# A change to a kernel

A Trainium2 kernel in raw Bass. Each change is traced through the code before it is run; then its result is given, and at the end why.

## The inputs

From the reference program:

~~~python
D_MODEL = 1024
BATCH = 1
SEQ = 2048
DEPTH = 2
CTX_LEN = 256
GRID_W = 64
N_MIXERS = 2
HGRN_HEADS = 8
HGRN_HEAD_DIM = D_MODEL // HGRN_HEADS
HGRN_WIDTH = HGRN_HEADS * HGRN_HEAD_DIM
CHUNK = 64
POOL_WINDOWS = (2, 4, 8, 16)
POOL_WIDTH = D_MODEL
POOL_GROUPS = len(POOL_WINDOWS)
POOL_GROUP_DIM = POOL_WIDTH // POOL_GROUPS
N_HGRN_LAYERS = (DEPTH + 1) // 2
N_POOL_LAYERS = DEPTH // 2
EPS = 1e-6
kernel_name = 'hybrid_hgrn2_pool_prefix_dit'
_drawn_inputs = setup_inputs
def setup_inputs(seed: int = 0) -> dict:
    key = jax.random.key(seed)
    ks = jax.random.split(key, 18)
    d, e, g = D_MODEL, HGRN_WIDTH, POOL_GROUP_DIM
    n = jax.random.normal
    return {
        'x': n(ks[0], (BATCH, SEQ, d), jnp.float32),
        'c': n(ks[1], (BATCH, d), jnp.float32),
        'ctx': n(ks[2], (BATCH, CTX_LEN, d), jnp.float32),
        'c_ctx': n(ks[3], (d,), jnp.float32),
        'ada_w': n(ks[4], (DEPTH, d, 3 * d), jnp.float32) * (0.5 * d ** -0.5),
        'ada_b': n(ks[5], (DEPTH, 3 * d), jnp.float32) * 0.02,
        'norm_w': 1.0 + 0.05 * n(ks[6], (DEPTH, d), jnp.float32),
        'hgrn_w_in': n(ks[7], (N_HGRN_LAYERS, d, 5 * e), jnp.float32) * d ** -0.5,
        'hgrn_lb_logits': 0.1 * n(ks[8], (N_HGRN_LAYERS, 2, e), jnp.float32),
        'hgrn_gnorm_w': 1.0 + 0.05 * n(ks[9], (N_HGRN_LAYERS, e), jnp.float32),
        'hgrn_w_out': n(ks[10], (N_HGRN_LAYERS, e, d), jnp.float32) * e ** -0.5,
        'pool_w_in': n(ks[11], (N_POOL_LAYERS, d, 2 * POOL_WIDTH), jnp.float32) * d ** -0.5,
        'pool_w_grp': n(ks[12], (N_POOL_LAYERS, POOL_GROUPS, g, g), jnp.float32) * g ** -0.5,
        'pool_scale': 1.0 + 0.05 * n(ks[13], (N_POOL_LAYERS, POOL_WIDTH), jnp.float32),
        'pool_w_out': n(ks[14], (N_POOL_LAYERS, POOL_WIDTH, d), jnp.float32) * POOL_WIDTH ** -0.5,
        'final_norm_w': 1.0 + 0.05 * n(ks[15], (d,), jnp.float32),
    }
def setup_inputs(seed=0):
    import zlib
    import numpy as np
    out = dict(_drawn_inputs(seed))
    spreads = {}
    factors = {'ctx': 8.0,
     'c_ctx': 8.0,
     'norm_w': 3.191,
     'hgrn_lb_logits': 8.0,
     'hgrn_gnorm_w': 5.732,
     'pool_scale': 6.186}
    for name, (base, spread) in spreads.items():
        noise = np.random.default_rng([zlib.crc32(name.encode()), seed]).standard_normal(out[name].shape)
        drawn = base * np.exp(spread * noise) if base else spread * noise
        out[name] = __import__('jax').numpy.asarray(drawn.astype(out[name].dtype))
    for name, factor in factors.items():
        out[name] = (out[name] * factor).astype(out[name].dtype)
    return out
~~~

## The kernel

This version passes the check below. Parts that the changes do not touch are left out, as marked.

~~~python
import concourse.bass as bass
from concourse import mybir
from contextlib import ExitStack
FP32 = mybir.dt.float32
FP32R = mybir.dt.float32r
BF16 = mybir.dt.bfloat16
U8 = mybir.dt.uint8
ALU = mybir.AluOpType
ACT = mybir.ActivationFunctionType
P = 128
D = 1024
KT = D // P
SEQ = 2048
CTX = 256
NCOL = CTX + SEQ
BLK = 512
NBLK = SEQ // BLK
HEADS = 8
CHUNK = 64
GRID_W = 64
WINDOWS = (2, 4, 8, 16)
EPS = 1e-6
CLAMP = 2.0 ** 60
R_ADAB, R_NORM, R_GN, R_LB, R_PS, R_C, R_CC, R_ALL = 0, 48, 64, 72, 88, 96, 104, 112
GROUPS = ([("v", "c")] + [("v", b) for b in range(NBLK)] + [("q", b) for b in range(NBLK)]
# ... lines 26 to 28 left out
NG = len(GROUPS)
SLICES = ["v", "q", "f", "b", "z"]
W_COL = {"f": 0, "b": 1, "v": 2, "q": 3, "z": 4}
NS = len(SLICES)
NHALF = 2 * NS
F0 = 9
X0 = 5
NV = 5
NX = NG - X0
NF = 10
NA = 8
LAST_OF = {k: max(i for i, g in enumerate(GROUPS) if g[0] == k) for k in SLICES}
assert NG == 23 and NX == 18
NLATE = 16
LCOL = 4 * D // NLATE
def late_pieces(st, first, top):
    if first:
        n = 4 if st == 9 else 3
        seen = range(3 * (st - 5), 3 * (st - 5) + n) if 5 <= st <= 9 else range(0)
        return seen[:1] if top else seen[1:]
    i = 2 * (st - 1) - (1 if top else 0)
    return range(i, i + 1) if 0 <= i < NLATE else range(0)
def late_sum_at(st, first):
    return {10: 0, 11: 1}.get(st) if first else {7: 0, 10: 1}.get(st)
LATE_ADD = 16
LATE_OUT = 19
def width(blk):
    return CTX if blk == "c" else BLK
def first_col(blk):
    return 0 if blk == "c" else CTX + blk * BLK
def chain_steps(fi):
    return sum(4 if i in (0, 5) else 8 for i in range(fi + 1))
NCHAIN = chain_steps(NF - 1)
AHEAD = 14
WO_ACT = (2, 3, 6, 7)
KEY_EARLY = 3
EXP_EARLY = range(F0 + 1, F0 + 5)
def lat(fi):
    return None if fi in (0, 5) else (fi - 1 if fi < 5 else fi - 2)
CUTS = {0: [(0, 2), (0, 3)], 5: [(0, 4), (0, 5)], 9: [(0, 6), (0, 7)],
        14: [(0, 8), (0, 9)], 19: [(1, 0), (1, 1)]}
RING = 4
def hybrid_kernel(nc, x, ctx, ada_w, ada_late, vecs, w_in, w_out, pool_w_in, pool_w_grp, pool_w_out,
                  final_w, ident_in, mask_in, inv_in, out):
    x1_d = nc.dram_tensor("x1_scratch", (SEQ, D), FP32, kind="Internal").ap()
    gt_d = nc.dram_tensor("gated_scratch", (D, SEQ), FP32, kind="Internal").ap()
    gy_d = nc.dram_tensor("pooled_scratch", (D, SEQ), FP32, kind="Internal").ap()
    gate_d = nc.dram_tensor("gate_scratch", (32, P), FP32, kind="Internal").ap()
    es = ExitStack()
    with es:
# ... lines 79 to 94 left out
        def sem(name):
            return es.enter_context(nc.semaphore(name))
        bank = [es.enter_context(nc.psum_tensor(f"bank{i}", [P, BLK], FP32)) for i in range(8)]
        PJ0, PJ1, TB, AB, U0, U1, OB, MB = range(8)
        MROW = (U0, OB, MB, PJ1)
# ... lines 100 to 200 left out
        def og_tile(which, layer, i):
            if layer == 0 and i < 2:
                return og_early[i][which]
            return {"raw": og, "hi": og_hi, "lo": og_lo, "bf": og_bf}[which][:, i % 2, :, :]
# ... lines 205 to 215 left out
        def wo_raw(layer, k):
            if layer == 0:
                return wo_raw0[:, k, :]
            return wo_raw1a[:, k, :] if k < 4 else wo_raw1b[:, k - 4, :]
        def slot0(n):
            return hf1_at + (n + 1) * 2 * D * 4
        cursor[0] = w_at
        py = place("py", [P, 2, 2, NBLK, BLK], FP32)
# ... lines 224 to 229 left out
        wgrp = place("wgrp", [P, 2, 2, 2 * P], FP32)
        assert cursor[0] <= slot0(0)
        cursor[0] = slot0(0)
        pw_raw = place("pw_raw", [P, 2, 4, P], FP32)
        pxa = place("pxa", [P, 2, BLK], FP32)
        assert cursor[0] == slot0(1)
        pw_hi_a = place("pw_hi_a", [P, 2, 4, P], FP32R)
        pxb = place("pxb", [P, 2, BLK], FP32)
        assert cursor[0] == slot0(2)
        pw_lo_a = place("pw_lo_a", [P, 2, 4, P], FP32R)
        upad = place("upad", [P, 2, 8, 80], FP32)
        dd = place("dd", [P, 2, 8, 80], FP32)
        def pw(which, m):
            a, b = {"hi": (pw_hi_a, pw_hi_b), "lo": (pw_lo_a, pw_lo_b), "bf": (pw_bf_a, pw_bf_b)}[which]
            return a[:, m, :, :] if m < 2 else b[:, m - 2, :, :]
        s = {}
        for n in """const_in vec_in set_pe set_act set_dve mod_done mrow_act mrow_dve tr_done
                    hf_ready h_ready w_cut w_part proj_done proj_read v_tr v_ready clamped ln1p sg_ready
                    k_ready lf_ready scanned centred e1_ready e_ready gates_x small x_done kt_tr kt_ready a_done
                    a_masked a_summed u_done w_step q2_ready o_done o_read sq_ready o_tr rs_ln rs_ready og_mul og_ready
                    late_acc wo_act late_mm late_sum late_tr late_row gate_out gate_in ohi_ready olo_ready obf_ready
                    obf0_ready yg_ready wo_cut wo_ready y_done x1_ready nrm_act xn_ready tr1_done hf1_ready
                    h1_ready pw_cut pw_part pl_chain p_ready y_mm y_read pclamped pln1p psg_ready gy_ready inv_in
                    fw_in zero_done fin_act head_vec c1_chain xn0 gy_mul0 h1_hi_ready y_left x_left last_act last_fw fin_right cv_ready qp_ready h_mod""".split():
            s[n] = sem(n)
        for n, slots in (("ada_in", KT), ("late_in", 2), ("x_in", 8), ("raw_in", 2), ("og_out", NBLK), ("ot_in", 2), ("xr_in", 3),
                         ("x1_out", 3), ("praw_in", 2), ("wgrp_in", 2), ("gy_out", 2 * NBLK), ("wo_in", 4), ("out_done", 3)):
            for i in range(slots):
                s[f"{n}{i}"] = sem(f"{n}{i}")
        block = es.enter_context(nc.Block())
        def need(e, name, per, h, c):
            v = h * per + c
            if not isinstance(v, int) or v > 0:
                e.wait_ge(s[name], v)
        def wait_weights(e, layer, k):
            if layer == 1:
                e.wait_ge(s["wo_act"], len(WO_ACT) + k + 1)
            elif k in WO_ACT:
                e.wait_ge(s["wo_act"], WO_ACT.index(k) + 1)
            else:
                e.wait_ge(s["wo_cut"], k + 1 - sum(i < k for i in WO_ACT))
        def heads(e, body):
            for h in range(HEADS):
                body(h, h == 0, h == HEADS - 1)
        NT0 = NCOL // P
        NTL = SEQ // P
        GT0 = [(0, 2)] + [(2 + 4 * b, 4) for b in range(NBLK)]
        def load_x0(sp, t):
            if t >= 8:
                g = next(i for i, (a, n) in enumerate(GT0) if a <= t - 8 < a + n)
                sp.wait_ge(s["tr_done"], KT * (g + 1))
            src = ctx[t * P:(t + 1) * P, :] if t < 2 else x[(t - 2) * P:(t - 1) * P, :]
            sp.dma_start(xt0[:, t % 8, :], src).then_inc(s[f"x_in{t % 8}"], 16)
        def out_bank(layer, i):
            return PJ0 if (i + layer) % 2 == 0 else OB
        def tile_of(i):
            return 4 * (NBLK - 1 - i // 4) + i % 4
        def bf_ready(e, layer, i):
            if i == 0:
                e.wait_ge(s["obf0_ready"], layer + 1)
            else:
                e.wait_ge(s["obf_ready"], (NTL - 1) * layer + i)
        def load_gated(sp, layer, i):
            n, t = NTL * layer + i, tile_of(i)
            if i >= 2:
                sp.wait_ge(s["olo_ready"], n - 1)
                bf_ready(sp, layer, i - 2)
            if i % 4 == 0:
                b = t // 4
                if layer == 0:
                    sp.wait_ge(s[f"og_out{b}"], 16 * HEADS)
                else:
                    for par in range(2):
                        sp.wait_ge(s[f"gy_out{NBLK * par + b}"], 16 * 2 * 2)
            src = (gt_d, gy_d)[layer]
            sp.dma_start(og_tile("raw", layer, i),
                         src[:, t * P:(t + 1) * P].rearrange("(k p) n -> p k n", p=P)).then_inc(s[f"ot_in{i % 2}"], 16)
        def store_gy(sp, g):
            for n in range(2 * NBLK):
                if g == 3 and n == 2 * NBLK - 1:
                    sp.wait_ge(s["proj_done"], HEADS * NG + 64)
                    sp.dma_start(gateb[:, :], gate_d[3 * KT:4 * KT, :].rearrange("(a k) n -> a (k n)", a=1)
                                 .to_broadcast([P, D])).then_inc(s["gate_in"], 16)
                    sp.dma_start(fwb[:, :], final_w.to_broadcast([P, D])).then_inc(s["fw_in"], 16)
                sp.wait_ge(s["gy_ready"], 2 * NBLK * g + n + 1)
                if g == 3 and n == 2 * NBLK - 1:
                    load_gated(sp, 1, 1)
                row = g * 2 * P + (n // NBLK) * P
                b = NBLK - 1 - n % NBLK
                sp.dma_start(gy_d[row:row + P, b * BLK:(b + 1) * BLK],
                             py[:, g % 2, n // NBLK, b, :]).then_inc(s[f"gy_out{NBLK * (g % 2) + b}"], 16)
                if g == 3 and n == NBLK:
                    sp.wait_ge(s["pw_cut"], 32)
                    load_gated(sp, 1, 0)
                    sp.wait_ge(s["proj_done"], HEADS * NG + 61)
                    for j in range(2, 4):
                        sp.dma_start(wo_raw1b[:, 2 * j - 4:2 * j - 2, :],
                                     pool_w_out.rearrange("(k p) n -> p k n", p=P)[:, 2 * j:2 * j + 2, :]
                                     ).then_inc(s[f"wo_in{j}"], 16)
                    t = tile_of(0)
                    sp.wait_ge(s["p_ready"], 33)
                    sp.dma_start(xr[:, 0, :], x1_d[t * P:(t + 1) * P, :]).then_inc(s["xr_in0"], 16)
        def store_out(sp, i):
            sp.wait_ge(s["fin_act"], i + 1)
            t = tile_of(i)
            if i < NTL - 1:
                sp.dma_start(out[t * P:(t + 1) * P, :], xr[:, i % 3, :]).then_inc(s[f"out_done{i % 3}"], 16)
            else:
                sp.dma_start(out[t * P:(t + 1) * P, 0:BLK], xr[:, i % 3, 0:BLK]).then_inc(s["out_done0"], 16)
                sp.wait_ge(s["fin_right"], 1)
                sp.dma_start(out[t * P:(t + 1) * P, BLK:D], xr[:, i % 3, BLK:D]).then_inc(s["out_done0"], 16)
        def ppool_free(act, g, n):
            act.wait_ge(s["p_ready"], 1 + g * 8 + max(n - 1, 0))
        def gy_free(act, g, n):
            if n >= 2:
                act.wait_ge(s["gy_ready"], g * 8 + n - 1)
        rms_n = [0]
        def rms(act, src, junk, row, t):
            act.activation(junk, src, ACT.Square, accum_out=ssq[:, row, t:t + 1]).then_inc(s["nrm_act"], 1)
            rms_n[0] += 1
            act.wait_ge(s["nrm_act"], rms_n[0])
            act.activation(rstd[:, row, t:t + 1], ssq[:, row, t:t + 1], ACT.Ln, scale=1.0 / D,
                           bias=eps[:, 0:1]).then_inc(s["nrm_act"], 1)
            rms_n[0] += 1
            act.wait_ge(s["nrm_act"], rms_n[0])
            act.activation(rstd[:, row, t:t + 1], rstd[:, row, t:t + 1], ACT.Exp, scale=-0.5
                           ).then_inc(s["nrm_act"], 1)
            rms_n[0] += 1
        def token_stats(act, t):
            act.wait_ge(s[f"x_in{t % 8}"], 16 * (t // 8 + 1))
            rms(act, xt0[:, t % 8, :], junk0[:, :], 0, t)
        def stats_behind(g, k):
            if g == 0:
                return GT0[1][0] + 3 if k == 2 else None
            if g + 1 == len(GT0) or k % 2:
                return None
            return GT0[g + 1][0] + k // 2
        def token_pair(act, t):
            for i in (t, t + 1):
                act.wait_ge(s[f"x_in{i % 8}"], 16 * (i // 8 + 1))
                act.activation(junk0[:, :], xt0[:, i % 8, :], ACT.Square, accum_out=ssq[:, 0, i:i + 1]
                               ).then_inc(s["nrm_act"], 1)
                act.wait_ge(s["nrm_act"], 3 * t + i - t + 1)
            act.activation(rstd[:, 0, t:t + 2], ssq[:, 0, t:t + 2], ACT.Ln, scale=1.0 / D,
                           bias=eps[:, 0:1]).then_inc(s["nrm_act"], 2)
            act.wait_ge(s["nrm_act"], 3 * t + 4)
            act.activation(rstd[:, 0, t:t + 2], rstd[:, 0, t:t + 2], ACT.Exp, scale=-0.5
                           ).then_inc(s["nrm_act"], 2)
            rms_n[0] += 6
        def modulate_first(act, g):
            w = GT0[g][1] * P
            for k in range(KT):
                n = KT * g + k
                act.wait_ge(s["tr_done"], n + 1)
                if n >= 2:
                    act.wait_ge(s["hf_ready"], n - 1)
                row = 1 if g == 0 else 0
                act.activation(hf0[:, n % 2, 0:w], bank[(AB, U1)[n % 2]][:, 0:w], ACT.Identity,
                               scale=gmul[:, row, k:k + 1], bias=gadd[:, row, k:k + 1]).then_inc(s["h_mod"], 1)
                if stats_behind(g, k) is not None:
                    token_stats(act, stats_behind(g, k))
        @block.sync
        def _(sp):
            sp.dma_start(vrow[:, :], vecs).then_inc(s["vec_in"], 16)
            sp.dma_start(ident[:, :], ident_in).then_inc(s["const_in"], 16)
            sp.dma_start(maskf[:, :, :], mask_in).then_inc(s["const_in"], 16)
            def load_half(h, m):
                need(sp, "w_cut", NHALF, h, m - 1)
                sp.dma_start(w_raw[:, m % 2, :, :].rearrange("p k n -> p (k n)"),
                             w_in[bass.ds(h, 1), m, :, :].rearrange("a p n -> (a p) n")).then_inc(s[f"raw_in{m % 2}"], 16)
            for k in range(KT):
                sp.dma_start(ada_sb[:, k, :, :], ada_w[0, k * P:(k + 1) * P, 0:2 * D].rearrange("p (a n) -> p a n", a=2)
                             ).then_inc(s[f"ada_in{k}"], 16)
            for t in range(2):
                load_x0(sp, t)
            load_half(0, 0)
            load_half(0, 1)
            for t in range(2, 8):
                load_x0(sp, t)
            def load_late(h, i):
                need(sp, "late_acc", NLATE, h, i - 1)
                sp.dma_start(ada1[i % 2][:, :], ada_late[i % KT, bass.ds(h * 2 + i // KT, 1), :, :].rearrange("a p n -> (a p) n")
                             ).then_inc(s[f"late_in{i % 2}"], 16)
            def head(h, first, last):
                for st in range(NG):
# ... lines 415 to 429 left out
            for j in range(4):
                sp.dma_start(wo_raw0[:, 2 * j:2 * j + 2, :],
                             w_out[2 * j * P:2 * (j + 1) * P, :].rearrange("(k p) n -> p k n", p=P)
                             ).then_inc(s[f"wo_in{j}"], 16)
            load_gated(sp, 0, 0)
            sp.wait_ge(s["proj_done"], (HEADS - 1) * NG + 22)
            load_gated(sp, 0, 1)
            sp.wait_ge(s["x_done"], NX * HEADS)
            sp.wait_ge(s["o_done"], NA * HEADS)
# ... lines 439 to 442 left out
            for i in range(NTL):
                if 0 < i < NTL - 1:
                    load_gated(sp, 0, i + 1)
                t = tile_of(i)
                if i >= 3:
# ... lines 448 to 451 left out
            def load_slices(g, ms):
                for m in ms:
                    n = 8 * g + m
                    if n >= 2:
                        sp.wait_ge(s["pw_cut"], n - 1)
                    sl, half = m // 2, m % 2
                    col = (0 if sl < 2 else D) + g * 2 * P + (sl % 2) * P
                    sp.dma_start(pw_raw[:, n % 2, :, :],
                                 pw_v[:, 4 * half:4 * half + 4, col:col + P]).then_inc(s[f"praw_in{n % 2}"], 16)
# ... lines 461 to 481 left out
            for i in range(NTL):
                if 0 < i < NTL - 1:
                    load_gated(sp, 1, i + 1)
                t = tile_of(i)
                if i >= 3:
# ... lines 487 to 538 left out
            def round_gated(layer):
                for i in range(1, NTL):
                    n = NTL * layer + i
                    pool.wait_ge(s[f"ot_in{i % 2}"], 16 * (n // 2 + 1))
                    if i >= 2:
                        pool.wait_ge(s["y_done"], n - 1)
                    if n == 2:
                        pool.wait_ge(s["og_ready"], NBLK * HEADS)
                    pool.tensor_copy(og_tile("bf", layer, i), og_tile("raw", layer, i)).then_inc(s["obf_ready"], 1)
# ... lines 548 to 577 left out
        def _(act):
            act.preload_act_table_set("natural_log_exp_and_others")
            sa = [0]
            def step(ins):
                sa[0] += 1
                ins.then_inc(s["set_act"], 1)
                act.wait_ge(s["set_act"], sa[0])
# ... lines 585 to 600 left out
            def gate_exp(h, st):
                xi = st - X0
                w = width(GROUPS[st][1])
                need(act, "proj_done", NG, h, st + 1)
                need(act, "x_done", NX, h, xi - 1)
                act.activation(xa[:, xi % 2, 0:w], bank[PJ0 + (h * NG + st) % 2][:, 0:w], ACT.Exp, scale=-1.0
                               ).then_inc(s["proj_read"], 1)
            def key_copy(h, fi):
                if 0 <= fi < NF:
                    n = 2 if fi in (0, 5) else 4
                    need(act, "kt_tr", NF, h, fi + 1)
                    need(act, "u_done", NF, h, fi - 1)
                    if fi == 0:
                        need(act, "late_acc", NLATE, h, NLATE)
                    if fi == 1:
                        need(act, "late_mm", 2, h, 2)
                    act.activation(k_tok[:, fi % 2, 0:n, :],
                                   bank[TB][:, 0:n * P].rearrange("p (a b) -> p a b", b=P),
                                   ACT.Copy).then_inc(s["kt_ready"], 1)
            def head(h, first, last):
                for st in range(NG):
# ... lines 622 to 639 left out
                    if last and st == NG - 1:
                        round_tile(0, 0)
                        round_tile(0, 1)
                        round_weights(0, WO_ACT[:2])
                    if X0 <= st < NG:
# ... lines 645 to 655 left out
                            fi = st - F0
                            o = 0 if kind == "f" else 2
                            if fi == 0:
                                need(act, "head_vec", 2, h, 1)
                                need(act, "v_tr", NV, h, NV)
                            need(act, "sg_ready", NX, h, xi + 1)
                            act.activation(xb[:, p, 0:w], xa[:, p, 0:w], ACT.Ln, scale=hv[:, o + 1:o + 2],
                                           bias=hv[:, o:o + 1]).then_inc(s["lf_ready"], 1)
                            need(act, "kt_tr", NF, h, fi - 2)
                            if fi >= 4:
                                need(act, "a_done", NA, h, sum(lat(i) is not None for i in range(fi - 2)))
                            act.activation(kp[:, fi % 3, 0:w], xa[:, p, 0:w], ACT.Identity,
                                           scale=hv[:, 6 + o // 2:7 + o // 2], bias=hv[:, o + 1:o + 2]
                                           ).then_inc(s["k_ready"], 1)
                    if st + 1 in EXP_EARLY:
                        gate_exp(h, st + 1)
                    if st - (F0 + 2) >= KEY_EARLY:
                        key_copy(h, st - (F0 + 2))
                    fi = st - F0
                    if 0 <= fi < NF:
                        p = (fi + 4) % 2
                        fwd = fi < 5
                        n = 4 if fi in (0, 5) else 8
                        bc = xb[:, p, 0:n * CHUNK].rearrange("p (c t) -> p c t", t=CHUNK)
                        need(act, "scanned", NF, h, fi + 1)
                        need(act, "cv_ready", NF, h, fi)
                        mid = bc[:, :, CHUNK // 2 - 1] if fwd else bc[:, ::-1, CHUNK // 2]
                        act.activation(em[:, 0:n], mid, ACT.Exp).then_inc(s["small"], 1)
                        need(act, "centred", NF, h, fi + 1)
                        need(act, "small", NF, h, fi + 1)
                        act.activation(xb[:, p, 0:n * CHUNK], xa[:, p, 0:n * CHUNK], ACT.Exp).then_inc(s["e1_ready"], 1)
                        act.activation(xa[:, p, 0:n * CHUNK], xa[:, p, 0:n * CHUNK], ACT.Exp, scale=-1.0
                                       ).then_inc(s["e_ready"], 1)
                    if last and st == NG - 1:
                        round_weights(0, WO_ACT[2:])
                    if last and st == 21:
                        act.wait_ge(s["late_row"], 1)
                        act.dma_start(gate_d, grow[:, :]).then_inc(s["gate_out"], 16)
                    fi = st - (F0 + 4)
                    if 1 <= fi < 5:
                        b = GROUPS[F0 + fi][1]
                        need(act, "o_done", NA, h, fi)
                        need(act, f"og_out{b}", 16, h, 0)
                        act.activation(o_t[:, b, :], bank[OB][:, :], ACT.Copy).then_inc(s["o_read"], 1)
                    if st in (0, 2) and not first:
                        store_gated(act, h, -2 if st == 0 else -1)
                    if st >= F0 + 12:
                        store_gated(act, h, st - (F0 + 12))
                    bi = st - (F0 + 10)
                    if 0 <= bi < NBLK:
                        b = NBLK - 1 - bi
                        need(act, "o_read", NA, h, 4 + bi + 1)
                        for j in range(4):
                            if j >= 2:
                                need(act, "sq_ready", 4 * NBLK, h, 4 * bi + j - 1)
                            act.activation(junkh[:, j % 2, :], o_t[:, b, j * P:(j + 1) * P], ACT.Square,
                                           accum_out=hss[:, j:j + 1]).then_inc(s["sq_ready"], 1)
                        need(act, "sq_ready", 4 * NBLK, h, 4 * (bi + 1))
                        need(act, "og_mul", NBLK, h, bi)
                        act.activation(hrs[:, :], hss[:, :], ACT.Ln, scale=1.0 / P, bias=eps[:, 0:1]
                                       ).then_inc(s["rs_ln"], 1)
                        need(act, "rs_ln", NBLK, h, bi + 1)
                        act.activation(hrs[:, :], hrs[:, :], ACT.Exp, scale=-0.5).then_inc(s["rs_ready"], 1)
            def round_tile(layer, i):
                n = NTL * layer + i
                act.wait_ge(s[f"ot_in{i % 2}"], 16 * (n // 2 + 1))
                if i >= (2 if layer else 4):
                    act.wait_ge(s["y_done"], n - 1)
                act.activation(og_tile("hi", layer, i), og_tile("raw", layer, i), ACT.Copy).then_inc(s["ohi_ready"], 1)
            def store_gated(act, h, bi):
                b = (NBLK - 1 - bi) % NBLK
                need(act, "og_ready", NBLK, h, bi + 1)
                row = h * P - P if bi < 0 else h * P
                act.dma_start(gt_d[bass.ds(row, P), b * BLK:(b + 1) * BLK], o_t[:, b, :]
                              ).then_inc(s[f"og_out{b}"], 16)
            def round_weights(layer, ks):
                for k in ks:
                    act.wait_ge(s[f"wo_in{k // 2}"], 16 * (layer + 1))
                    act.activation(wo_hi[layer][:, k, :], wo_raw(layer, k), ACT.Copy).then_inc(s["wo_act"], 1)
            heads(act, head)
            store_gated(act, HEADS, -2)
            act.activation(og_tile("bf", 0, 0), og_tile("raw", 0, 0), ACT.Copy).then_inc(s["obf0_ready"], 1)
            store_gated(act, HEADS, -1)
            round_tile(0, 2)
            for i in range(NTL + 1):
                if 1 < i < NTL - 1:
                    round_tile(0, i + 1)
                if i < NTL:
                    t = tile_of(i)
                    act.wait_ge(s["x1_ready"], i + 1)
                    act.dma_start(x1_d[t * P:(t + 1) * P, :], xr[:, i % 3, :]).then_inc(s[f"x1_out{i % 3}"], 16)
                    rms(act, xr[:, i % 3, :], xn[:, i % 2, :], 1, i)
                if i == 1:
                    act.wait_ge(s["set_dve"], 6)
                if i >= 1:
                    n = i - 1
                    for k in range(KT):
                        if k % 4 == 0:
                            act.wait_ge(s["tr1_done"], 2 * n + k // 4 + 1)
                        if k == 0 and n >= 2:
                            act.wait_ge(s["h1_ready"], 2 * (n - 1))
                        mod = act.activation(hf1[:, n % 2, k, :], bank[TB + k // 4][:, k % 4 * P:(k % 4 + 1) * P],
                                             ACT.Identity, scale=gmul[:, 2, k:k + 1], bias=gadd[:, 2, k:k + 1])
                        if k % 4 == 3:
                            mod.then_inc(s["hf1_ready"], 1)
            for g in range(4):
                for st in range(4 * NBLK):
                    sl = st // NBLK
                    if g == 3 and st == 14:
                        act.wait_ge(s["proj_done"], HEADS * NG + 62)
                        round_weights(1, range(2))
                    if g == 3 and st == 15:
                        act.wait_ge(s["proj_done"], HEADS * NG + 63)
                        round_tile(1, 0)
                        round_weights(1, range(2, 5))
                    act.wait_ge(s["proj_done"], HEADS * NG + g * 16 + st + 1)
                    pj = bank[PJ0 + st % 2]
                    if sl < 2:
                        n = st
                        ppool_free(act, g, n)
                        act.activation(upad[:, n % 2, :, 8:8 + GRID_W],
                                       pj[:, :].rearrange("p (r w) -> p r w", w=GRID_W),
                                       ACT.Copy).then_inc(s["proj_read"], 1)
                    else:
                        n = st - 8
                        gy_free(act, g, n)
                        act.activation(pxa[:, n % 2, :], pj[:, :], ACT.Exp, scale=-1.0)
                        act.activation(pxb[:, n % 2, :], pj[:, :], ACT.Copy).then_inc(s["proj_read"], 1)
                        act.wait_ge(s["pclamped"], g * 8 + n + 1)
                        act.activation(pxa[:, n % 2, :], pxa[:, n % 2, :], ACT.Ln, bias=1.0).then_inc(s["pln1p"], 1)
                        act.wait_ge(s["pln1p"], g * 8 + n + 1)
                        act.activation(pxa[:, n % 2, :], pxa[:, n % 2, :], ACT.Exp, scale=-1.0
                                       ).then_inc(s["psg_ready"], 1)
            round_weights(1, range(5, KT))
            act.activation(og_bf[:, 0, :, :], og[:, 0, :, :], ACT.Copy).then_inc(s["obf0_ready"], 1)
            act.wait_ge(s["gy_ready"], 32)
            for i in range(NTL - 1):
                round_tile(1, i + 1)
                act.wait_ge(s["x1_ready"], NTL + i + 1)
                rms(act, xr[:, i % 3, :], xn[:, i % 2, :], 2, i)
            i = NTL - 1
            act.wait_ge(s["x_left"], 1)
            act.activation(xn[:, i % 2, 0:BLK], xr[:, i % 3, 0:BLK], ACT.Square, accum_out=ssq[:, 2, i:i + 1]
                           ).then_inc(s["last_act"], 1)
            act.wait_ge(s["last_act"], 1)
            act.activation(ssq[:, 2, i + 2:i + 3], ssq[:, 2, i:i + 1], ACT.Identity, scale=1.0 / D, bias=eps[:, 0:1]
                           ).then_inc(s["last_act"], 1)
            act.wait_ge(s["x1_ready"], 2 * NTL)
            act.activation(xn[:, i % 2, BLK:D], xr[:, i % 3, BLK:D], ACT.Square, accum_out=ssq[:, 2, i + 1:i + 2]
                           ).then_inc(s["last_act"], 1)
            act.wait_ge(s["last_act"], 3)
            act.activation(rstd[:, 2, i:i + 1], ssq[:, 2, i + 1:i + 2], ACT.Ln, scale=1.0 / D,
                           bias=ssq[:, 2, i + 2:i + 3]).then_inc(s["last_act"], 1)
            act.wait_ge(s["last_act"], 4)
            act.activation(rstd[:, 2, i:i + 1], rstd[:, 2, i:i + 1], ACT.Exp, scale=-0.5).then_inc(s["nrm_act"], 3)
            act.wait_ge(s["nrm_act"], 3 * (NT0 + 2 * NTL))
            act.wait_ge(s["last_fw"], 2)
            act.activation(xr[:, i % 3, BLK:D], xn[:, (i + 1) % 2, BLK:D], ACT.Identity, scale=rstd[:, 2, i:i + 1]
                           ).then_inc(s["fin_right"], 1)
        @block.vector
        def _(dve):
            seq = [0]
            def step(ins):
                seq[0] += 1
                ins.then_inc(s["c1_chain"], 1)
                dve.wait_ge(s["c1_chain"], seq[0])
            step(dve.memset(eps[:, :], EPS))
            step(dve.memset(zero_col[:, :], 0.0))
            step(dve.memset(one_col[:, :], 1.0))
            step(dve.memset(reset[:, :], 1.0))
            step(dve.memset(reset[:, 0:BLK:CHUNK], 0.0))
            dve.wait_ge(s["const_in"], 32)
# ... lines 828 to 842 left out
            def normalise(t):
                dve.wait_ge(s["nrm_act"], 3 * (t + 1 if t != 2 else 4))
                dve.tensor_scalar(xt0[:, t % 8, :], xt0[:, t % 8, :], rstd[:, 0, t:t + 1], None,
                                  ALU.mult).then_inc(s["xn0"], 1)
# ... lines 847 to 906 left out
            def head_vectors(h):
                dve.tensor_copy(hv[:, :], head_tab[:, bass.ds(h, 1), :].rearrange("p a b -> p (a b)")
                                ).then_inc(s["head_vec"], 1)
                need(dve, "head_vec", 2, h, 1)
            def head(h, first, last):
                if not first:
                    head_vectors(h)
                for st in range(NG):
# ... lines 915 to 963 left out
                    if last and st == NG - 1:
                        rest_tile(0, 0)
                        rest_tile(0, 1)
                    if 0 <= fb < NF:
                        need(dve, "e_ready", NF, h, fb + 1)
# ... lines 969 to 1011 left out
                        need(dve, "o_done", NA, h, ai + 1)
                        dve.tensor_tensor(o_t[:, b, :], bank[OB][:, :], o_t[:, b, :], ALU.add
                                          ).then_inc(s["o_read"], 1)
                    fi = st - (F0 + 3)
                    if 6 <= fi < NF:
                        ai = lat(fi)
                        need(dve, "a_masked", NA, h, ai + 1)
                        need(dve, "o_done", NA, h, ai)
                        dve.tensor_tensor(asum[:, :, :], am[:, GROUPS[F0 + fi][1], :, :], am_b[:, :, :], ALU.add
                                          ).then_inc(s["a_summed"], 1)
                    if 0 < fi < NF:
                        advance(h, fi)
                    fi = st - (F0 + 2)
                    if 0 <= fi < NF and lat(fi) is not None:
                        ai = lat(fi)
                        d = 0 if ai < 4 else 1
                        if ai == 0:
                            need(dve, "a_done", NA, h, 1)
                        if d == 1:
                            need(dve, "a_summed", 4, h, ai - 4)
                        dve.copy_predicated(am[:, ai, :, :] if d == 0 else am_b[:, :, :],
                                            mask[:, d:d + 1, :].to_broadcast([P, 4, CHUNK]),
                                            bank[AB][:, 0:4 * CHUNK].rearrange("p (a b) -> p a b", b=CHUNK)
                                            ).then_inc(s["a_masked"], 1)
                    if st >= F0 + 11:
                        gate_out(h, st - (F0 + 11))
                    late_piece(h, late_pieces(st, first, False))
            def late_piece(h, pieces):
                for i in pieces:
                    k, half = i % KT, i // KT
                    need(dve, f"late_in{i % 2}", 8 * NLATE, h, 16 * (i // 2 + 1))
                    if k == 0:
                        need(dve, "late_mm", 2, h, half - 1)
                        dve.tensor_scalar(lacc[:, half, :], ada1[i % 2][:, :], head_tab[:, k, 4:5], None, ALU.mult
                                          ).then_inc(s["late_acc"], 1)
                    else:
                        need(dve, "late_acc", NLATE, h, i)
                        dve.scalar_tensor_tensor(lacc[:, half, :], ada1[i % 2][:, :], head_tab[:, k, 4:5],
                                                 lacc[:, half, :], ALU.mult, ALU.add).then_inc(s["late_acc"], 1)
            def rest_tile(layer, i):
                n = NTL * layer + i
                dve.wait_ge(s["ohi_ready"], n + 1)
                dve.tensor_tensor(og_tile("lo", layer, i), og_tile("raw", layer, i), og_tile("hi", layer, i).bitcast(FP32),
                                  ALU.subtract).then_inc(s["olo_ready"], 1)
            def normalise_out(h, bi):
                b = (NBLK - 1 - bi) % NBLK
                need(dve, "rs_ready", NBLK, h, bi + 1)
                o = o_t[:, b, :].rearrange("p (a b) -> p a b", b=P)
                dve.tensor_tensor(o, o, hrs[:, :].unsqueeze(2).to_broadcast([P, 4, P]), ALU.mult
                                  ).then_inc(s["og_mul"], 1)
            def gate_out(h, bi, turned=MB):
                b = (NBLK - 1 - bi) % NBLK
                need(dve, "o_tr", NBLK, h, bi + 1)
                need(dve, "head_vec", 2, h, 0 if bi < 0 else 2)
                need(dve, "x_done", NX, h, NX - NBLK + bi + 1 if bi >= 0 else 0)
                dve.scalar_tensor_tensor(o_t[:, b, :], bank[turned][:, :], hg[:, 0:1], q_t[:, b, :],
                                         ALU.mult, ALU.mult).then_inc(s["og_ready"], 1)
            def rest_weights(layer, ks):
                for k in ks:
                    wait_weights(dve, layer, k)
                    dve.tensor_tensor(wo_lo[layer][:, k, :], wo_raw(layer, k),
                                      wo_hi[layer][:, k, :].bitcast(FP32), ALU.subtract).then_inc(s["wo_ready"], 1)
            heads(dve, head)
            normalise_out(HEADS, -1)
            dve.wait_ge(s["late_sum"], HEADS + 1)
            step(dve.tensor_copy(gadd[:, 2, :], late[:, KT:2 * KT]))
            dve.scalar_tensor_tensor(gmul[:, 2, :], late[:, 2 * KT:3 * KT], 1.0, vcol[:, R_NORM + KT:R_NORM + 2 * KT],
                                     ALU.add, ALU.mult).then_inc(s["set_dve"], 1)
            def add_residual(layer, i):
                n = NTL * layer + i
                dve.wait_ge(s["y_done"], n + 1)
                for j in range(2):
                    y = bank[out_bank(layer, i) + j]
                    c = slice(j * BLK, (j + 1) * BLK)
                    dve.tensor_tensor(xn[:, i % 2, c], y[:, :], gateb[:, c], ALU.mult).then_inc(s["yg_ready"], 1)
                dve.wait_ge(s[f"xr_in{i % 3}"], 16 * (layer * len(range(i % 3, NTL, 3)) + i // 3 + 1))
                dve.wait_ge(s["yg_ready"], 2 * n + 2)
                dve.tensor_tensor(xr[:, i % 3, :], xr[:, i % 3, :], xn[:, i % 2, :], ALU.add).then_inc(s["x1_ready"], 1)
            rest_weights(0, range(KT))
            gate_out(HEADS, -1, TB)
            for b in range(NBLK):
                dve.wait_ge(s[f"og_out{b}"], 16 * HEADS)
            dve.wait_ge(s["gate_in"], 16)
            rest_tile(0, 2)
            for i in range(NTL + 1):
                if 1 < i < NTL - 1:
                    rest_tile(0, i + 1)
                if i < NTL:
                    if i >= 2:
                        dve.wait_ge(s["tr1_done"], 2 * (i - 1))
                    add_residual(0, i)
                    dve.wait_ge(s["nrm_act"], 3 * (NT0 + i + 1))
                    dve.tensor_scalar(xn[:, i % 2, :], xr[:, i % 3, :], rstd[:, 1, i:i + 1], None,
                                      ALU.mult).then_inc(s["xn_ready"], 1)
                if i >= 1:
                    n = i - 1
                    slot, cols = n // 4, slice(n % 4 * P, (n % 4 + 1) * P)
                    for j in range(2):
                        ks = slice(4 * j, 4 * j + 4)
                        dve.wait_ge(s["hf1_ready"], 2 * n + j + 1)
                        dve.tensor_copy(h1_hi[:, slot, ks, cols], hf1[:, n % 2, ks, :]).then_inc(s["h1_hi_ready"], 1)
                        dve.wait_ge(s["h1_hi_ready"], 2 * n + j + 1)
                        dve.tensor_tensor(h1_lo[:, slot, ks, cols], hf1[:, n % 2, ks, :],
                                          h1_hi[:, slot, ks, cols].bitcast(FP32), ALU.subtract).then_inc(s["h1_ready"], 1)
            dve.wait_ge(s["inv_in"], 16)
            pc = [0]
            def link(ins):
                pc[0] += 1
                ins.then_inc(s["pl_chain"], 1)
                dve.wait_ge(s["pl_chain"], pc[0])
            def pool_group(g, w):
                for st in range(4 * NBLK):
                    sl, b = st // NBLK, NBLK - 1 - st % NBLK
                    if g == 3 and st == 14:
                        rest_weights(1, range(1))
                    if g == 3 and st == 15:
                        rest_tile(1, 0)
                        rest_weights(1, range(1, 3))
                    if sl < 2:
                        n = st
                        dve.wait_ge(s["proj_read"], HEADS * NG + 16 * g + st + 1)
                        cur = upad[:, n % 2, :, :]
                        size, i = 1, 0
                        while size < w:
                            ln = 80 - 2 * size + 1
                            link(dve.tensor_tensor(dd[:, i, :, 0:ln], cur[:, :, 0:ln], cur[:, :, size:size + ln],
                                                   ALU.add))
                            cur = dd[:, i, :, :]
                            size, i = 2 * size, 1 - i
                        tgt = dd[:, i, :, 0:GRID_W]
                        link(dve.tensor_tensor(tgt, cur[:, :, 8 - w // 2:8 - w // 2 + GRID_W],
                                               inv[:, g:g + 1, :].to_broadcast([P, 8, GRID_W]), ALU.mult))
                        if g >= 2:
                            dve.wait_ge(s[f"gy_out{NBLK * (g % 2) + b}"], 16 * 2 * (g // 2))
                        dve.tensor_tensor(py[:, g % 2, sl, b, :].rearrange("p (r w) -> p r w", w=GRID_W),
                                          tgt, upad[:, n % 2, :, 8:8 + GRID_W], ALU.subtract
                                          ).then_inc(s["p_ready"], 1)
                        dve.wait_ge(s["p_ready"], 1 + 8 * g + n + 1)
                    else:
                        n = st - 8
                        o = sl - 2
                        if n < NBLK:
                            for oo in range(2):
                                dve.wait_ge(s["y_mm"], 8 * g + 2 * n + 2)
                                dve.tensor_scalar(py[:, g % 2, oo, b, :], bank[U0 + oo][:, :],
                                                  vcol[:, R_PS + 2 * g + oo:R_PS + 2 * g + oo + 1], None,
                                                  ALU.mult).then_inc(s["y_read"], 1)
                        dve.wait_ge(s["proj_read"], HEADS * NG + 16 * g + st + 1)
                        dve.tensor_scalar(pxa[:, n % 2, :], pxa[:, n % 2, :], CLAMP, None, ALU.min
                                          ).then_inc(s["pclamped"], 1)
                        dve.wait_ge(s["psg_ready"], 8 * g + n + 1)
                        dve.wait_ge(s["y_read"], 8 * g + min(2 * n + 2, 8))
                        dve.tensor_tensor(pxb[:, n % 2, :], pxb[:, n % 2, :], pxa[:, n % 2, :], ALU.mult
                                          ).then_inc(s["gy_mul0"], 1)
                        dve.wait_ge(s["gy_mul0"], 8 * g + n + 1)
                        dve.tensor_tensor(py[:, g % 2, o, b, :], py[:, g % 2, o, b, :], pxb[:, n % 2, :],
                                          ALU.mult).then_inc(s["gy_ready"], 1)
            for g, w in enumerate(WINDOWS):
                pool_group(g, w)
            rest_weights(1, range(3, KT))
            dve.wait_ge(s["gate_in"], 32)
            dve.wait_ge(s["fw_in"], 16)
            for i in range(NTL - 1):
                rest_tile(1, i + 1)
                add_residual(1, i)
                dve.wait_ge(s["nrm_act"], 3 * (NT0 + NTL + i + 1))
                dve.wait_ge(s["x1_ready"], NTL + i + 1)
                dve.scalar_tensor_tensor(xr[:, i % 3, :], xr[:, i % 3, :], rstd[:, 2, i:i + 1], fwb[:, :],
                                         ALU.mult, ALU.mult).then_inc(s["fin_act"], 1)
            i = NTL - 1
            for j in range(2):
                c = slice(j * BLK, (j + 1) * BLK)
# ... lines 1184 to 1200 left out
        def _(pe):
            def wide_parts(out_ap, hi, lo, m_hi, start):
                pe.matmul(out_ap, hi, m_hi, start=start, stop=False)
                pe.matmul(out_ap, lo, m_hi, start=False, stop=False)
            def narrow_part(out_ap, bf, m_lo, stop):
                return pe.matmul(out_ap, bf, m_lo, start=False, stop=stop)
# ... lines 1207 to 1223 left out
            def transposes(n0, ks, tiles, src, done, ready, ready_sem, hf_sem, banks):
                pe.wait_ge(ready_sem, ready)
                for k in ks:
                    n = n0 + k
                    if n >= 2:
                        pe.wait_ge(hf_sem, n - 1)
                    for i, t in enumerate(tiles):
                        last = pe.transpose(bank[banks[n % 2]][:, i * P:(i + 1) * P],
                                            src[:, t % 8, k * P:(k + 1) * P], ident[:, :])
                    last.then_inc(done, 1)
            def transpose_first(g, ks):
                t0, nt = GT0[g]
                transposes(KT * g, ks, range(t0, t0 + nt), xt0, s["tr_done"], t0 + nt, s["xn0"], s["h_mod"],
                           (AB, U1))
            transpose_first(0, range(KT))
            def project_wide(h, st, first):
                kind, blk = GROUPS[st]
                sl = SLICES.index(kind)
                w, col = width(blk), first_col(blk)
                if st == 0 or GROUPS[st - 1][0] != kind:
                    need(pe, "w_cut", NHALF, h, 2 * sl + 2)
                need(pe, "proj_read", NG, h, st - 1)
# ... lines 1246 to 1253 left out
            def project_narrow(h, st):
                kind, blk = GROUPS[st]
                sl = SLICES.index(kind)
                w, col = width(blk), first_col(blk)
                pj = bank[PJ0 + (h * NG + st) % 2][:, 0:w]
                for k in range(KT):
                    b = (NHALF * h + 2 * sl + k // 4) % RING
                    last = narrow_part(pj, w_bf[:, b, k % 4, :], h_lo[:, k, col:col + w], k == KT - 1)
                last.then_inc(s["proj_done"], 1)
            def turn_out(h, bi, to=MB):
                b = (NBLK - 1 - bi) % NBLK
                need(pe, "og_mul", NBLK, h, bi + 1)
                need(pe, "og_ready", NBLK, h, bi)
                for j in range(4):
                    last = pe.transpose(bank[to][:, j * P:(j + 1) * P], o_t[:, b, j * P:(j + 1) * P], ident[:, :])
                last.then_inc(s["o_tr"], 1)
            def head(h, first, last_head):
                for st in range(NG):
                    if st <= AHEAD and (st or first):
                        project_wide(h, st, first)
                    project_narrow(h, st)
# ... lines 1275 to 1389 left out
            def out_narrow(layer, i):
                bf_ready(pe, layer, i)
                for k in range(KT):
                    if i == 0:
                        pe.wait_ge(s["wo_ready"], KT * layer + k + 1)
                    for j in range(2):
                        c = slice(j * BLK, (j + 1) * BLK)
                        last = narrow_part(bank[out_bank(layer, i) + j][:, :], og_tile("bf", layer, i)[:, k, :],
                                           wo_lo[layer][:, k, c], k == KT - 1)
                last.then_inc(s["y_done"], 1)
            def out_proj(layer, i):
                out_wide(layer, i)
                out_narrow(layer, i)
# ... lines 1403 to 1417 left out
            def mix_group(g, i):
                par, b = g % 2, NBLK - 1 - i
                if i == 0:
                    pe.wait_ge(s[f"wgrp_in{par}"], g // 2 * 16 + 16)
                pe.wait_ge(s["p_ready"], 1 + g * 8 + NBLK + i + 1)
                if i:
                    pe.wait_ge(s["y_read"], g * 8 + 2 * i)
                for o in range(2):
                    for k in range(2):
                        last = pe.matmul(bank[U0 + o][:, :], wgrp[:, par, k, o * P:(o + 1) * P],
                                         py[:, par, k, b, :], start=(k == 0), stop=(k == 1))
                    last.then_inc(s["y_mm"], 1)
# ... lines 1430 to 1457 left out
            for g in range(4):
                for st in range(4 * NBLK):
                    if g or st:
                        pool_project(g, st)
                    if 8 <= st < 12:
# ... lines 1463 to 1477 left out
def kernel(**inputs):
# ... lines 1479 to 1510 left out
    for name, v in host:
        v = _np.ascontiguousarray(v)
        arrays[f"in_{name}"] = v
        args.append(nc.dram_tensor(f"in_{name}", v.shape, _mybir.dt.from_np(v.dtype), kind="ExternalInput").ap())
    args.append(nc.dram_tensor("out_0", (SEQ, D), FP32, kind="ExternalOutput").ap())
# ... lines 1516 to 1519 left out
~~~

## The check

Each version is built for the chip and then run in the instruction-level simulator with its race detector on. The run must end, and the outputs must be finite and agree with the reference within bounds. A version can fail by a data race, a semaphore race, a deadlock, NaN or inf, wrong values, a read of memory that it has not written, or a refusal by the build. The simulator fills memory that was never written with NaN and refuses most reads of bytes that still belong to an earlier tile.

## Change 1, to the kernel above

~~~diff
--- before.py
+++ after.py
@@ -312,8 +312,6 @@
                                  .to_broadcast([P, D])).then_inc(s["gate_in"], 16)
                     sp.dma_start(fwb[:, :], final_w.to_broadcast([P, D])).then_inc(s["fw_in"], 16)
                 sp.wait_ge(s["gy_ready"], 2 * NBLK * g + n + 1)
-                if g == 3 and n == 2 * NBLK - 1:
-                    load_gated(sp, 1, 1)
                 row = g * 2 * P + (n // NBLK) * P
                 b = NBLK - 1 - n % NBLK
                 sp.dma_start(gy_d[row:row + P, b * BLK:(b + 1) * BLK],
@@ -326,6 +324,7 @@
                         sp.dma_start(wo_raw1b[:, 2 * j - 4:2 * j - 2, :],
                                      pool_w_out.rearrange("(k p) n -> p k n", p=P)[:, 2 * j:2 * j + 2, :]
                                      ).then_inc(s[f"wo_in{j}"], 16)
+                    load_gated(sp, 1, 1)
                     t = tile_of(0)
                     sp.wait_ge(s["p_ready"], 33)
                     sp.dma_start(xr[:, 0, :], x1_d[t * P:(t + 1) * P, :]).then_inc(s["xr_in0"], 16)
@@ -738,8 +737,8 @@
             store_gated(act, HEADS, -1)
             round_tile(0, 2)
             for i in range(NTL + 1):
-                if 1 < i < NTL - 1:
-                    round_tile(0, i + 1)
+                if i == 1 or 2 < i < NTL - 1:
+                    round_tile(0, 3 if i == 1 else i + 1)
                 if i < NTL:
                     t = tile_of(i)
                     act.wait_ge(s["x1_ready"], i + 1)
@@ -1094,8 +1093,8 @@
             dve.wait_ge(s["gate_in"], 16)
             rest_tile(0, 2)
             for i in range(NTL + 1):
-                if 1 < i < NTL - 1:
-                    rest_tile(0, i + 1)
+                if i == 1 or 2 < i < NTL - 1:
+                    rest_tile(0, 3 if i == 1 else i + 1)
                 if i < NTL:
                     if i >= 2:
                         dve.wait_ge(s["tr1_done"], 2 * (i - 1))
~~~

### Trace

1. The hunks, in order.
 - `store_gy`: `load_gated(sp, 1, 1)` leaves g=3, n=7, where it stood behind `gy_ready` >= 32. It touches `og[:, 1]`, `gy_d`, `ot_in1`.
 - `store_gy`: the call enters the g=3, n=4 block, after `load_gated(sp, 1, 0)` and two `wo_raw1b` loads.
 - ScalarE layer-0 output loop: `round_tile(0, 3)` runs at i=1 instead of i=2 (`og`, `og_hi[:, 1]`, `ohi_ready`).
 - VectorE layer-0 output loop: `rest_tile(0, 3)` makes the same move (`og_lo[:, 1]`, `olo_ready`).

2. ScalarE order. Before: tile 2, then i=2 gives 3, i=3 gives 4, up to i=14 giving 15. After: i=1 gives 3, i=2 nothing, i=3 gives 4. Each tile is rounded once, in ascending order, so `ohi_ready` counts still name the same tiles. VectorE changes identically.

3. Can the earlier tile 3 hang? `round_tile(0, 3)` waits `ot_in1` >= 16*(3//2+1) = 32. That load is issued at SP trip i=2 after `olo_ready` >= 2 and `obf_ready` >= 1, both fed by tile 1, which was split earlier. The `x1_out` kind of wait sits under `if i >= 3`. The tile-3 load needs no `x1_ready` 2 from the printed lines. VectorE at i=1 waits `ohi_ready` >= 4; ScalarE gets there after trip 0, whose `x1_ready` 1 VectorE has already produced. No cycle shows.

4. Is `og_hi[:, 1]` or `og_lo[:, 1]` still in use? Tiles 0 and 1 of layer 0 live in `og_early`, so tile 3 is the first user of slot 1. Tile 4 still waits `y_done` >= 3 before reusing slot 0. Tile 5 waits `y_done` >= 4, which covers tile 3. These two hunks hold on the printed lines.

5. Source of the moved load. Tile 1 is `tile_of(1)` = 13, in block 3. With i=1 there is no `gy_out` wait of its own. The preceding `load_gated(sp, 1, 0)` waits `gy_out3` and `gy_out7` >= 64. Block 3 is stored at n=0 and n=4 of each group; parity 0 has groups 0 and 2, so four stores make 64, and parity 1 the same. Full counts mean landed data, as the Trainium skill's DMA page says of completion semaphores. The DRAM read is sound.

6. Completion count: `ot_in1` had 8 layer-0 loads, 128; this makes 144. The pool reader waits 16*(17//2+1) = 144. Consistent.

7. Destination. What memory is `og[:, 1]` at g=3? The placement of `og` is in left-out lines, but the overlay constrains it. `slot0(n)` is `hf1_at + (n + 1) * 8192`. At `slot0(0)` lie `pw_raw` (2*4*128*4 = 4096 bytes) and `pxa` (2*512*4 = 4096), asserted to end at `slot0(1)`. There `pw_hi_a` takes 4096 and `pxb` 4096. Two tiles of eight 128-wide fp32 blocks, as in `og`, also make 8192, each tile 4096. The guards fit exactly: `load_gated(sp, 1, 0)` follows `pw_cut` >= 32, the last use of `pw_raw`; tile 1's load followed `gy_ready` >= 32, the last use of `pxa`. `round_tile(1, 1)` likewise follows `gy_ready` 32, matching `pxb` under `og_hi[:, 1]`. So `og[:, 1]` lies over `pxa`, inferred from these fits.

8. Which guard remains at n=4? SP has waited `gy_ready` >= 24+4+1 = 29, `pw_cut` 32, the block-3 stores, and `proj_done` `HEADS*NG+61`. The 61st projection is g=3, st=12, gate n=4. Gates n=5, 6, 7 (st 13 to 15) remain possible: ScalarE writes `pxa[:, n % 2, :]` with Exp, VectorE clamps it, ScalarE applies Ln and Exp, VectorE multiplies it into `pxb`. Nothing on SP waits for `gy_ready` 30, 31 or 32 before the moved DMA.

9. Reverse order: does ScalarE or VectorE wait for the load before touching `pxa`? `gy_free` waits only `gy_ready`; `pclamped`, `pln1p` and `psg_ready` never involve `ot_in1`. `round_tile(1, 0)` at st=15 waits `ot_in0` only. For n=7 the DMA write over both halves of `pxa` and the Exp write into `pxa[:, 1, :]` are therefore unordered both ways.

10. Weighing: the layer-0 hunks close, and the DRAM side is ordered by `gy_out`. The moved load loses the `gy_ready` 32 guard and meets live gate scratch. The detector should report the unordered DMA and engine accesses; corrupted gates would be only the later consequence. The remaining doubt is the unseen placement of `og`. The forecast is a data race on `pxa`/`og[:, 1]`.

Verdict before the run: it fails with a data race (chance of passing: 8 in 100).

### Result

The version failed with a data race.

~~~text
RaceCondition: Single-core race (core 0)
WRITE(og_112) without proper synchronization with prior op READ(pxa_133) which is DVE instruction #2248, but this WRITE is only synchronized with DVE instructions through #2246. The current op is SDMA packets on HWDGE queue of SP (qSPDynamicHW) engines 0,1,2,3,4,5,6,7,8,9,10,11,12,13,14,15 (#345 on engine 0).
Prior Instruction I-11151 : DVE TensorTensor wait:S[y_read]>=32 out=[dt.float32@pxb_135_set+512:[[1024, 128], [1, 512]]] in=[dt.float32@pxb_135_set+512:[[1024, 128], [1, 512]], dt.float32@pxa_133_set+512:[[1024, 128], [1, 512]]] op=AluOpType.mult  update:S[gy_mul0]++1
Current Instruction I-847 :  SP DMACopy out=[dt.float32@og_112_set+1024:[[2048, 128], [128, 8], [1, 128]]] in=[dt.float32@pooled_scratch_set+1664:[[2048, 128], [262144, 8], [1, 128]]] queue=qSPDynamicHW mode=Copy oob_is_err=True cce_op=AluOpType.bypass single_packet=False ant_dge_precooked=True  update:S[ot_in1]+=16
~~~

## Trying a fix

Steps 7 to 9 found this. I-847 writes og[:, 1] with DVE ordered only through #2246; #2248, I-11151, reads pxa+512, matching gate n=5 after n=4's `gy_ready` 29. The load must follow `gy_mul0` 32, the last `pxa` read, which still comes before `gy_ready` 32.

~~~diff
--- before.py
+++ after.py
@@ -312,4 +312,6 @@
                                  .to_broadcast([P, D])).then_inc(s["gate_in"], 16)
                     sp.dma_start(fwb[:, :], final_w.to_broadcast([P, D])).then_inc(s["fw_in"], 16)
+                    sp.wait_ge(s["gy_mul0"], 32)
+                    load_gated(sp, 1, 1)
                 sp.wait_ge(s["gy_ready"], 2 * NBLK * g + n + 1)
                 row = g * 2 * P + (n // NBLK) * P
@@ -325,5 +327,4 @@
                                      pool_w_out.rearrange("(k p) n -> p k n", p=P)[:, 2 * j:2 * j + 2, :]
                                      ).then_inc(s[f"wo_in{j}"], 16)
-                    load_gated(sp, 1, 1)
                     t = tile_of(0)
                     sp.wait_ge(s["p_ready"], 33)
~~~

`gy_mul0` reaches 32 at the last multiply that reads `pxa`; VectorE waited `psg_ready` 32 first, so ScalarE is covered too. That count precedes `gy_ready` 32, so no cycle arises, and `ot_in1` still reaches 144. The load stays earlier than originally. The pool copy goes into `og_bf[:, 1]`: its unseen placement likely avoids `py` and `pxb`. The layer-0 moves look sound. Chance of passing: 88 in 100.

The patched version passed the check.

The run confirms that `gy_mul0` 32 closes the race and that the rest passes with it; the patched version was not run on a chip. The patch cures the fault, keeps the layer-0 moves and gives up the load's place in the n=4 block. The load now goes out only one VectorE multiply ahead of the count that guarded it before the change. The placement of `og_bf` was a guess at left-out lines.

## Why change 1 failed

The deciding rule comes from the message and from the code's semaphores: a DMA write must be ordered after the last read of the overlaid bytes. Before the change, the wait for `gy_ready` 32 in front of the load protected them, since VectorE signals that count after gate n=7's last read of `pxa`. A chip would be exposed too: the Trainium skill's architecture page calls unsynchronised access to the same memory a real hazard, and gated data landing in `pxa` could corrupt gates 5 to 7, depending on when it lands. Not run on a chip.

The trace in hindsight. The forecast was right. Step 8 decided it, with step 7 supplying the overlay and step 9 excluding the reverse order. Step 7 rested on a guess about the left-out placement of `og`, which the message confirms for `pxa`. Its companion inference, `pxb` under `og_hi[:, 1]`, is not shown by the message. Step 7 also called `gy_ready` 32 the last use of `pxa`, which is inexact: the last read is the multiply that signals `gy_mul0` 32, and the multiply behind `gy_ready` 32 reads `py` and `pxb`. Step 9 worked gate n=7, while the reported read fits n=5, already listed in step 8. Steps 3 and 4 partly rested on left-out waits and placements; the patched version keeps the earlier layer-0 tile 3 and passes, which settles that doubt for the check. It also bears out the moved load's `gy_d` source and `ot_in1` count at its new place behind `gy_mul0` 32.

To carry over. When a DMA load into a buffer overlaid on scratch is moved earlier, list every later access to that scratch and compare the wait count still ahead of the load with the count that the last access signals; correct source and completion counts do not protect the destination.
